# A change to a kernel

A Trainium2 kernel in raw Bass. Each change is traced through the code before it is run; then its result is given, and at the end why.

## The inputs

From the reference program:

~~~python
D_MODEL = 1024
BATCH = 1
SEQ = 256
DEPTH = 2
HG_HEADS = 4
HG_DK = 128
HG_DV = 128
HG_F = HG_HEADS * HG_DK
HG_V = HG_HEADS * HG_DV
HG_CHUNK = 64
SB_HEADS = 8
SB_DH = 64
SB_W = SB_HEADS * SB_DH
SB_BLOCK = 128
PEER_HEADS = 8
PEER_NKEYS = 128
PEER_N = PEER_NKEYS * PEER_NKEYS
PEER_DKEY = 128
PEER_TOPK = 16
PEER_TOK_BLOCK = 16
DN_ALPHA = (2.0 * DEPTH) ** 0.25
DN_BETA = (8.0 * DEPTH) ** -0.25
LN_EPS = 1e-5
RMS_EPS = 1e-6
IN_SIZES = (HG_F, HG_F, HG_V, HG_V, SB_W, SB_W, SB_W, D_MODEL, D_MODEL)
IN_WIDTH = sum(IN_SIZES)
IN_SPLITS = tuple(int(s) for s in np.cumsum(IN_SIZES)[:-1])
GRID_W = 64
CTX_LEN = 256
N_MIXERS = 2
N_HEADS = 16
N_KV_HEADS = 4
HEAD_DIM = D_MODEL // N_HEADS
GROUP = N_HEADS // N_KV_HEADS
Q_DIM = N_HEADS * HEAD_DIM
KV_DIM = N_KV_HEADS * HEAD_DIM
WINDOW = 128
BLOCK = 128
ROPE_THETA = 10000.0
ROPE_QUARTER = HEAD_DIM // 4
CONV_WIDTH = 3
D_FF = 2816
N_MOD = 9
NEG_INF = -1e30
HALF_STEP = 0.5
_drawn_inputs = setup_inputs
def setup_inputs(seed=0):
    out = dict(first_inputs(seed))
    for name, value in second_inputs(seed + 1).items():
        if name != "x":
            out[name + "_2"] = value
    return out
def setup_inputs(seed=0):
    import zlib
    import numpy as np
    out = dict(_drawn_inputs(seed))
    spreads = {}
    factors = {'b_ada': 4.563, 'lb_logits': 8.0, 'hg_norm_g': 32.316, 'attn_sink_2': 8.0}
    for name, (base, spread) in spreads.items():
        noise = np.random.default_rng([zlib.crc32(name.encode()), seed]).standard_normal(out[name].shape)
        drawn = base * np.exp(spread * noise) if base else spread * noise
        out[name] = jnp.asarray(drawn.astype(out[name].dtype))
    for name, factor in factors.items():
        out[name] = (out[name] * factor).astype(out[name].dtype)
    return out
~~~

## The kernel

This version passes the check below. Parts that the changes do not touch are left out, as marked.

~~~python
import math
from contextlib import ExitStack
import numpy as np
import concourse.bass as bass
from concourse import mybir
F32 = mybir.dt.float32
U32 = mybir.dt.uint32
F32R = mybir.dt.float32r
ALU = mybir.AluOpType
ACT = mybir.ActivationFunctionType
AX_X = mybir.AxisListType.X
P = 128
D = 1024
KC = D // P
# ... lines 15 to 39 left out
LEVELS = (64, 32, 16, 8, 4, 2, 1)
# ... lines 41 to 45 left out
        self.sem = sem
        self.base = 0
    def at(self, k):
        return self.base + k
# ... lines 50 to 55 left out
        self.count.base = self.n
# ... lines 57 to 92 left out
class WeightStream:
# ... lines 94 to 109 left out
    def group(self, after=0):
        at = self.now + after
# ... lines 112 to 124 left out
        at = g.starts(t, 2 * half)
# ... lines 126 to 137 left out
    def feed(self, sp, f=0, n=None):
        g = self.group()
        n = g.n if n is None else n
# ... lines 141 to 160 left out
    def first_tile(self, g):
        return (g, 0) + g.place(0, 0) if g is not None and g.split else None
    def split_hi(self, act, tile, quarters=range(QUARTERS)):
        if tile is None:
# ... lines 165 to 173 left out
    def split_lo(self, dve, tile, quarters=range(QUARTERS)):
        if tile is None:
            return
        g, t, parity, _ = tile
# ... lines 178 to 186 left out
        parity, at = g.place(j, turn)
# ... lines 188 to 215 left out
        unit, at = 2 * t + c0 // 4, c0 % 4
# ... lines 217 to 222 left out
def _build(nc, ctx, a, out):
# ... lines 224 to 236 left out
    ident = sb("ident", [P, P])
    tri = sb("tri", [P, P])
    before = sb("before", [P, P])
    before_neg = sb("before_neg", [P, P])
    ones = sb("ones", [P, P])
    level_mask = sb("level_mask", [P, len(LEVELS) + 1, P], U32)
    iota16 = sb("iota16", [P, TOPK])
    vcol = sb("vcol", [P, 4, P])
# ... lines 245 to 257 left out
    ps = ctx.enter_context(nc.psum_tensor("ps", [P, 4, 1024], F32))
# ... lines 259 to 277 left out
    def carve(*shapes, of=None):
        whole = arena if of is None else of
        at, out_ = 0, []
# ... lines 281 to 304 left out
    act_ready = signal("act_ready")
# ... lines 306 to 345 left out
    merged = signal("merged")
    merged_rounded = signal("merged_rounded")
    merged_split = signal("merged_split")
    ln_variance = signal("ln_variance_made")
# ... lines 350 to 407 left out
        at = MOD_BESIDE * l
# ... lines 409 to 433 left out
    with nc.Block(no_gpsimd_drain=True) as block:
        @block.sync
        def _(sp):
# ... lines 437 to 453 left out
            small(ident[:], a["k_ident"])
# ... lines 455 to 461 left out
        def _(pe):
            pe.wait_ge(loaded.sem, loaded.base)
            for g, n in enumerate(group_rows):
                pe.transpose(ps[:, 0, g * P:g * P + n], vrows[0:n, g, :], ident[0:n, 0:n]) \
                    .then_inc(pe_done.sem, 1)
        @block.scalar
        def _(act):
            act.wait_ge(vec_ready.sem, vec_ready.at(1))
            for k, at in enumerate((V_C, V_C2, V_CCTX)):
                ins = act.activation(cond[:, :, k], vcol[:, 0, at:at + 8], ACT.Silu)
            ins.then_inc(act_ready.sem, 1)
        @block.vector
        def _(dve):
# ... lines 475 to 478 left out
            for g, n in enumerate(group_rows):
                ins = dve.tensor_copy(vcol[:, g, 0:n], ps[:, 0, g * P:g * P + n])
# ... lines 481 to 485 left out
            v.link(dve.tensor_tensor(lbcol[:, 1, 0, :], vcol[:, 3, V_LB:V_LB + 4],
                                     vcol[:, 3, V_LB + 4:V_LB + 8], ALU.subtract))
# ... lines 488 to 523 left out
    def project_features(pe, t, bank, x_parts, j=None, turn=None, arrive=None):
        g = weights.group()
        last = sum(g.each) - 1
        if j is None:
            j, turn = t % 2, t // 2
        for start, n, parts in weights.sections(pe, t, j, turn):
            if arrive is not None:
# ... lines 531 to 560 left out
    def project_tokens(pe, t, place, x_parts, arrive=None):
        g = weights.group()
        last = sum(g.each) - 1
        for start, n, parts in weights.sections(pe, t, t % 2, t // 2):
            if arrive is not None:
# ... lines 566 to 578 left out
    def split_ahead(act=None, dve=None, tile=None, quarters=range(QUARTERS)):
        if not weights.group().split:
            return
        if act is not None:
            weights.split_hi(act, weights.next_tile(*tile), quarters)
        if dve is not None:
# ... lines 585 to 596 left out
    def ada_modulation(l):
        n = ADA_FIRST
        dst, bias = adacol[:, l, :], vcol[:, 0, V_BADA + 48 * l:V_BADA + 48 * (l + 1)]
# ... lines 600 to 602 left out
        with nc.Block(no_gpsimd_drain=True) as block:
            @block.sync
            def _(sp):
                weights.feed(sp)
                for dst, src in ((tri, "k_tri"), (before, "k_before"), (before_neg, "k_before_neg"),
                                 (level_mask, "k_levels")):
# ... lines 609 to 612 left out
            def _(pe):
# ... lines 614 to 619 left out
                def turn_tokens():
                    pe.wait_ge(tokens_loaded.sem, 16)
                    for t in range(TT):
                        for c in range(KC):
                            at = c % 4 * SEQ + t * P
                            mm = pe.transpose(ps[:, 2 + c // 4, at:at + P],
                                              x_tok[:, t, c * P:(c + 1) * P], ident[:])
# ... lines 627 to 682 left out
                    dve.wait_ge(pair_modulated.sem, pair_modulated.at(pair + 1))
                    at = slice(2 * pair, 2 * pair + 2)
                    v.link(dve.tensor_copy(hT_hi[:, at, :], full[:, at, :]))
                    dve.tensor_tensor(hT_lo[:, at, :], full[:, at, :], hT_hi[:, at, :].bitcast(F32),
                                      ALU.subtract).then_inc(pair_split.sem, 1)
                    if pair + 1 < KC // 2:
                        weights.split_lo(dve, split_first, (pair + 1,))
            split_base = pair_split.base
            cols_ready.base += 1
            pe_done.base += 1
            pair_modulated.base += KC // 2
            pair_split.base += KC // 2
            def arrive(pe, pair):
                pe.wait_ge(pair_split.sem, split_base + pair + 1)
            return arrive
        return register
    def context_norm(scale, shift, gain, full, experts, heads):
        normed = y_tok
        with nc.Block(no_gpsimd_drain=True) as block:
            fetching(block, experts, heads)
            @block.tensor
            def _(pe):
                for t in range(TT):
                    pe.wait_ge(act_ready.sem, act_ready.at(2 + t))
                    for c in range(KC):
                        mm = pe.transpose(ps[:, t, c * P:(c + 1) * P],
                                          normed[:, t, c * P:(c + 1) * P], ident[:])
                    mm.then_inc(pe_done.sem, 1)
            @block.scalar
            def _(act):
                s_ = Steps(act, act_step)
                for t in range(TT):
                    s_.link(act.activation(normed[:, t, :], z_tok[:, t, :], ACT.Square,
                                           accum_out=stat[:, t:t + 1]))
                act.activation(stat[:, 2:4], stat[:, 0:2], ACT.Sqrt, bias=eps[:], scale=1.0 / D) \
                   .then_inc(act_ready.sem, 1)
                act.wait_ge(vec_ready.sem, vec_ready.at(1))
                for t in range(TT):
                    act.activation(normed[:, t, :], z_tok[:, t, :], ACT.Copy,
                                   scale=stat[:, 4 + t:5 + t]).then_inc(act_ready.sem, 1)
                act.wait_ge(cols_ready.sem, cols_ready.at(1))
                for t in range(TT):
                    act.wait_ge(pe_done.sem, pe_done.at(t + 1))
                    for c in range(KC):
                        act.activation(full[:, c, t * P:(t + 1) * P], ps[:, t, c * P:(c + 1) * P],
                                       ACT.Identity, bias=shift(c), scale=scol[:, c:c + 1])
            @block.vector
            def _(dve):
                dve.scalar_tensor_tensor(out=scol[:], in0=scale, scalar=1.0, in1=gain,
                                         op0=ALU.add, op1=ALU.mult).then_inc(cols_ready.sem, 1)
                if heads:
                    experts.use(dve, 0, 0, 2)
                dve.wait_ge(act_ready.sem, act_ready.at(1))
                dve.reciprocal(stat[:, 4:6], stat[:, 2:4]).then_inc(vec_ready.sem, 1)
                for head in range(heads):
                    experts.use(dve, head, 0 if head else 2, TOPK)
        experts.end_phase(heads)
        cols_ready.base += 1
        pe_done.base += 2
        act_ready.base += 3
        vec_ready.base += 1
    def broadcast_row(pe, column, unit):
        for c in range(KC):
# ... lines 746 to 751 stand in the diff
        tokens = {4: ia, 6: vb}
        n = 7
        with nc.Block(no_gpsimd_drain=True) as block:
            @block.sync
            def _(sp):
                weights.feed(sp)
            arrive = entry(block) if entry else None
            @block.tensor
            def _(pe):
                for t in range(n):
                    unit_wait(pe, t % 2, t // 2)
                    if t in (4, 5, 6):
                        project_tokens(pe, t, tiles_of(t % 2), hT)
                    else:
                        project_features(pe, t, blocks_of(t % 2), hT, arrive=None if t else arrive)
                if l == 0:
                    pe.wait_ge(late_loaded.sem, 16 * 5)
            @block.scalar
            def _(act):
                for t in range(n):
                    split_ahead(act=act, tile=(t, t % 2, t // 2))
                    if t == 1:
                        product_wait(act, t)
                        act.activation(sg.rearrange("p h t -> p (h t)"), ps[:, t % 2, :], ACT.Sigmoid)
                        act.activation(km.rearrange("p h t -> p (h t)"), ps[:, t % 2, :],
                                       ACT.Sigmoid, scale=-1.0).then_inc(unit_free[t % 2].sem, 1)
                    elif t == 3:
                        act.wait_ge(forget_scaled.sem, forget_scaled.at(1))
                        act.activation(sg.rearrange("p h t -> p (h t)"),
                                       sg.rearrange("p h t -> p (h t)"), ACT.Ln) \
                           .then_inc(forget_logged.sem, 1)
                    elif t == 5:
                        product_wait(act, t)
                        act.activation(ga.rearrange("p t n -> p (t n)"), ps[:, t % 2, :],
                                       ACT.Sigmoid).then_inc(act_ready.sem, 1)
            @block.vector
            def _(dve):
                def scale_gates():
                    unit_wait(dve, 1, 1)
                    for h in range(HG_HEADS):
                        dve.tensor_scalar(km[:, h, :], km[:, h, :], lbcol[:, l, 1, h:h + 1], None,
                                          ALU.mult)
                    for h in range(HG_HEADS):
                        ins = dve.tensor_scalar(sg[:, h, :], sg[:, h, :], lbcol[:, l, 1, h:h + 1],
                                                lbcol[:, l, 0, h:h + 1], ALU.mult, ALU.add)
                    ins.then_inc(forget_scaled.sem, 1)
                if l:
                    renew(dve, Steps(dve, vec_step), 1)
                for t in range(n):
                    split_ahead(dve=dve, tile=(t, t % 2, t // 2))
                    if t == 0:
                        for ap in cleared:
                            dve.memset(ap, 0.0)
                        beside_columns(dve, Steps(dve, vec_step))
                    if t == 1:
                        continue
                    if t == 2:
                        scale_gates()
                    if t == 4:
                        dve.wait_ge(forget_logged.sem, forget_logged.at(1))
                        for h in range(HG_HEADS):
                            for m in range(TT):
                                b = h * TT + m
# ... lines 815 to 927 left out
    def mixers(l, qa, sg, km, ia, ga, oaT, tmp, beside, stick):
# ... lines 929 to 932 left out
        with nc.Block(no_gpsimd_drain=True) as block:
# ... lines 934 to 937 left out
            def _(pe):
# ... lines 939 to 985 left out
                for h in range(HG_HEADS):
                    for t in range(TT):
                        mm = pe.transpose(ps[:, 0, h * SEQ + t * P:h * SEQ + (t + 1) * P],
                                          o[:, t, h * P:(h + 1) * P], ident[:])
# ... lines 990 to 1005 left out
            def _(dve):
# ... lines 1007 to 1009 left out
                def take(n):
                    dve.wait_ge(pe_done.sem, pe_done.at(n + 1))
                    mask = level_mask[:, n, :].unsqueeze(1).to_broadcast([P, blocks, P])
# ... lines 1013 to 1074 left out
                for part in range(2):
                    for h in range(HG_HEADS):
                        gain = vcol[:, 3, V_HGG + 4 * l + h:V_HGG + 4 * l + h + 1]
# ... lines 1078 to 1120 left out
    def merge(block, l, oaT, obT, gates):
# ... lines 1122 to 1124 left out
        def _(sp):
            load_rows(sp, l, 0)
            weights.feed(sp)
        @block.tensor
        def _(pe):
            broadcast_row(pe, lambda c: adacol[:, l, 16 + c:17 + c], 2).then_inc(gate_row_made.sem, 1)
            for k, src in enumerate((oaT, obT)):
                if k:
                    pe.wait_ge(gate_row_kept.sem, gate_row_kept.at(1))
                project_features(pe, k, lambda b, k=k: ps[:, 2 * k + b // 4,
                                                          b % 4 * SEQ:(b % 4 + 1) * SEQ], src)
        @block.scalar
        def _(act):
            act.wait_ge(gate_row_made.sem, gate_row_made.at(1))
            act.copy(rows[:, 0, :], ps[:, 2, :]).then_inc(gate_row_kept.sem, 1)
            for t in range(2):
                split_ahead(act=act, tile=(t, t, 0))
            for pair in range(KC // 2):
                at = slice(2 * pair, 2 * pair + 2)
                act.wait_ge(merged.sem, merged.at(pair + 1))
                act.activation(hT_hi[:, at, :], own[:, at, :], ACT.Copy) \
                   .then_inc(merged_rounded.sem, 1)
        @block.vector
        def _(dve):
            v = Steps(dve, vec_step)
            def split(pair):
                at = slice(2 * pair, 2 * pair + 2)
                dve.wait_ge(merged_rounded.sem, merged_rounded.at(pair + 1))
                dve.tensor_tensor(hT_lo[:, at, :], own[:, at, :], hT_hi[:, at, :].bitcast(F32),
                                  ALU.subtract).then_inc(merged_split.sem, 1)
            split_ahead(dve=dve, tile=(0, 0, 0))
            product_wait(dve, 0)
            v.link(dve.tensor_tensor(own.rearrange("p (u b) t -> p u (b t)", u=2),
                                     own.rearrange("p (u b) t -> p u (b t)", u=2),
                                     ps[:, 0:2, :], ALU.mult))
            split_ahead(dve=dve, tile=(1, 1, 0), quarters=range(HI_EARLY))
            product_wait(dve, 1)
            for pair in range(KC // 2):
                at = slice(2 * pair, 2 * pair + 2)
                src = ps[:, 2 + pair // 2, pair % 2 * 512:(pair % 2 + 1) * 512]
                v.link(dve.tensor_tensor(other[:, at, :], other[:, at, :],
                                         src.rearrange("p (b t) -> p b t", t=SEQ), ALU.mult))
                dve.tensor_tensor(own[:, at, :], own[:, at, :], other[:, at, :], ALU.add) \
                   .then_inc(merged.sem, 1)
                if pair:
                    split(pair - 1)
                if pair == 2:
                    split_ahead(dve=dve, tile=(1, 1, 0), quarters=range(HI_EARLY, QUARTERS))
            split(KC // 2 - 1)
        split_base = merged_split.base
        for signal_ in (merged, merged_rounded, merged_split):
            signal_.base += KC // 2
        gate_row_made.base += 1
        gate_row_kept.base += 1
        weights.end()
        def ready(pe, pair):
            pe.wait_ge(merged_split.sem, split_base + pair + 1)
        return ready
    def output_projection(block, l, ready, scale, shift, full):
        weights.begin(f"o{l}")
        gain, offset = ln_cols(V_LNG, 1, l, 0), ln_cols(V_LNB, 2, l, 0)
        normed = y_tok
        @block.sync
        def _(sp):
# ... lines 1189 to 1194 stand in the diff
                at = c % 4 * SEQ + t * P
                return pe.transpose(ps[:, 2 + c // 4, at:at + P],
                                    normed[:, t, c * P:(c + 1) * P], ident[:])
# ... lines 1198 to 1209 stand in the diff
            split_ahead(act=act, tile=(0, 0, 0))
            for t in range(TT):
                split_ahead(act=act, tile=(1, 1, 0), quarters=range(t, 1 + t * (HI_EARLY - 1)))
                act.wait_ge(ln_variance.sem, ln_variance.at(t + 1))
                act.activation(stat[:, 4 + t:5 + t], stat[:, 2 * t + 1:2 * t + 2], ACT.Sqrt,
                               bias=ln_eps[:]).then_inc(ln_rooted.sem, 1)
            split_ahead(act=act, tile=(1, 1, 0), quarters=range(HI_EARLY, QUARTERS))
            act.wait_ge(cols_ready.sem, cols_ready.at(1))
            for pair in range(KC // 2):
                act.wait_ge(pair_turned.sem, pair_turned.at(pair + 1))
                for c in (2 * pair, 2 * pair + 1):
                    ins = act.activation(full[:, c, :],
                                         ps[:, 2 + c // 4, c % 4 * SEQ:(c % 4 + 1) * SEQ],
                                         ACT.Identity, bias=bcol[:, c:c + 1],
                                         scale=scol[:, c:c + 1])
                ins.then_inc(pair_modulated.sem, 1)
        @block.vector
        def _(dve):
            v = Steps(dve, vec_step)
            def residual(t, k):
                cols = slice(k * 512, (k + 1) * 512)
                v.link(dve.tensor_tensor(y_tok[:, t, cols], ps[:, k, t * 512:(t + 1) * 512],
                                         rows[:, 0, cols], ALU.mult))
                v.link(dve.scalar_tensor_tensor(out=x_tok[:, t, cols], in0=x_tok[:, t, cols],
                                                scalar=DN_ALPHA, in1=y_tok[:, t, cols],
                                                op0=ALU.mult, op1=ALU.add))
                at = 16 + 12 * t + 6 * k
                v.tick(dve.bn_stats(stat[:, at:at + 6], x_tok[:, t, cols]))
            split_ahead(dve=dve, tile=(0, 0, 0))
            v.tick(dve.scalar_tensor_tensor(out=bcol[:], in0=scale, scalar=1.0, in1=offset,
                                            op0=ALU.add, op1=ALU.mult))
            v.link(dve.scalar_tensor_tensor(out=scol[:], in0=scale, scalar=1.0, in1=gain,
                                            op0=ALU.add, op1=ALU.mult))
            dve.tensor_tensor(bcol[:], bcol[:], shift, ALU.add).then_inc(cols_ready.sem, 1)
            product_wait(dve, 0)
            for t in range(TT):
                residual(t, 0)
            for t in range(TT):
                if t:
                    product_wait(dve, 1)
                else:
                    dve.wait_ge(first_summed.sem, first_summed.at(1))
                residual(t, 1)
                v.wait()
                dve.bn_aggr(stat[:, 2 * t:2 * t + 2], stat[:, 16 + 12 * t:28 + 12 * t]) \
                   .then_inc(ln_variance.sem, 1)
                if t == 0:
                    split_ahead(dve=dve, tile=(1, 1, 0), quarters=(0,))
                dve.wait_ge(ln_rooted.sem, ln_rooted.at(t + 1))
                v.link(dve.reciprocal(stat[:, 8 + t:9 + t], stat[:, 4 + t:5 + t]))
                for part in range(1 + t):
                    n = D // (1 + t)
                    cols = slice(part * n, (part + 1) * n)
                    dve.tensor_scalar(normed[:, t, cols], x_tok[:, t, cols],
                                      stat[:, 2 * t:2 * t + 1], stat[:, 8 + t:9 + t],
                                      ALU.subtract, ALU.mult).then_inc(x_normed.sem, 1)
            for pair in range(KC // 2):
                dve.wait_ge(pair_modulated.sem, pair_modulated.at(pair + 1))
                at = slice(2 * pair, 2 * pair + 2)
                v.link(dve.tensor_copy(hT_hi[:, at, :], full[:, at, :]))
                dve.tensor_tensor(hT_lo[:, at, :], full[:, at, :], hT_hi[:, at, :].bitcast(F32),
                                  ALU.subtract).then_inc(pair_split.sem, 1)
                if pair + 1 < QUARTERS:
                    split_ahead(dve=dve, tile=(1, 1, 0), quarters=(pair + 1,))
# ... lines 1274 to 1282 left out
        ln_variance.base += TT
# ... lines 1284 to 1293 left out
    def ln_cols(at, group, l, k):
        first = at + (2 * l + k) * KC
        return vcol[:, group, first:first + KC]
    def peer_queries(block, l, hf_tok, pqT, keys, keysT, sc, arrive):
# ... lines 1298 to 1307 left out
        def _(pe):
# ... lines 1309 to 1311 left out
            def turn_keys(pe, pair):
# ... lines 1313 to 1316 left out
                for h in range(PEER_HEADS):
                    mm = pe.transpose(ps[:, 2, h * P:(h + 1) * P], keys[:, h, :], ident[:])
# ... lines 1319 to 1447 left out
    def peer_select(l, sc, best, bestf, cand, pos, p12, eq, sel, steps, bend, index, gate, experts,
# ... lines 1449 to 1469 left out
        with nc.Block(no_gpsimd_drain=True) as block:
# ... lines 1471 to 1489 left out
            def _(dve):
# ... lines 1491 to 1570 left out
                dst, bias = modcol[:, l, 72 - 4 * tiles:], vcol[:, 1 + l, V_BMOD + 72 - 4 * tiles:V_BMOD + 72]
# ... lines 1572 to 1587 left out
    class Experts:
# ... lines 1589 to 1680 left out
        def shared_cells(self, act, q, turn):
# ... lines 1682 to 1687 left out
            for r in range(SHARED):
                k = r * SHARE + SHARED_AT
                act.activation(self.diagonals[:, r, :], ident[:], ACT.Copy,
# ... lines 1691 to 1725 left out
            dve.tensor_tensor(self.acts, self.acts, self.gate.rearrange("p t h k -> p (t h k)"),
                              ALU.mult).then_inc(acts_weighed.sem, 1)
            dve.wait_ge(acts_weighed.sem, acts_weighed.at(1))
        def end(self):
            assert self.done == HEADS
            row_used.base += self.vector_before(HEADS * TOPK)
            row_summed.base += self.tensor_before(HEADS * TOPK)
            diagonal_made.base += self.tensor_before(HEADS * TOPK)
            cells_kept.base += HEADS - self.helped
            dots_kept.base += HEADS
            dots_bent.base += 1
            acts_weighed.base += 1
            tile_in_psum.base += HEADS // PEER_HEADS + (0 if self.own_last else 1)
            for s_ in range(GR):
                row_landed[s_].base += 16 * HEADS * TOPK // GR
    def fetching(block, experts, heads):
        if experts is not None:
            @block.gpsimd
            def _(gp):
                experts.fetch(gp, heads)
    def renew(dve, v, t):
        v.link(dve.tensor_tensor(x_tok[:, t, :], y_tok[:, t, :], rows[:, 1, :], ALU.mult))
        v.link(dve.tensor_tensor(x_tok[:, t, :], x_tok[:, t, :], rows[:, 2, :], ALU.add))
    def close_layer(l, experts):
        last = l == DEPTH - 1
        first, heads = experts.done, HEADS - experts.done
        late = max(first, HEADS - PEER_HEADS)
        looped = late - first
        normed = y_tok
        modulated = parts[:, 2048:4096].rearrange("p (c t) -> p c t", t=SEQ)
        ahead = weights.first_tile(weights.group())
        pairs = KC // 2
        later_units = (2 if last else 3, 1)
        def turned_place(t, c):
            if t == 0:
                return ps[:, 0, c * P:(c + 1) * P]
            at = c // 2 % 2 * 512 + c % 2 * P
            return ps[:, later_units[c // 4], at:at + P]
        summed_at, normed_at, turned_at, split_at = (24, 26, 28, 29) if last else (27, 28, 29, 30)
        if last:
            scale, shift = mod_cols(0, 1, 0), lambda c: modcol[:, 0, c, 0:1]
        else:
            scale, shift = adacol[:, 1, 8:16], lambda c: bcol[:, c:c + 1]
        with nc.Block(no_gpsimd_drain=True) as block:
            fetching(block, experts, heads)
            @block.sync
            def _(sp):
                load_rows(sp, l, 1)
            @block.tensor
            def _(pe):
                broadcast_row(pe, lambda c: adacol[:, l, 40 + c:41 + c], 3).then_inc(pe_done.sem, 1)
                if looped:
                    experts.shared_rows(pe, first, 0, True)
                    with pe.Fori(1, looped) as i:
                        experts.shared_rows(pe, first, i, False)
                for q in range(late, HEADS):
                    experts.shared_rows(pe, q, 0, q == late)
                    if q == turned_at:
                        pe.wait_ge(x_normed.sem, x_normed.at(1))
                        for c in range(KC):
                            mm = pe.transpose(turned_place(0, c), normed[:, 0, c * P:(c + 1) * P], ident[:])
                        mm.then_inc(turned.sem, 1)
                    if last and q == HEADS - 2:
# ... lines 1789 to 1800 stand in the diff
                def root_of_variance(t):
                    act.wait_ge(ln_variance.sem, ln_variance.at(t + 1))
                    act.activation(stat[:, 4 + t:5 + t], stat[:, 2 * t + 1:2 * t + 2], ACT.Sqrt,
                                   bias=ln_eps[:]).then_inc(ln_rooted.sem, 1)
                def root_of_squares(t):
                    act.wait_ge(x_renewed.sem, x_renewed.at(t + 1))
                    s_.link(act.activation(modulated[:, :, t * P:(t + 1) * P],
                                           x_tok[:, t, :].rearrange("p (c n) -> p c n", n=P),
                                           ACT.Square, accum_out=stat[:, 40 + t:41 + t]))
                    act.activation(stat[:, 42 + t:43 + t], stat[:, 40 + t:41 + t], ACT.Sqrt,
                                   bias=eps[:], scale=1.0 / D).then_inc(x_rooted.sem, 1)
                def modulate(t, c):
                    return act.activation(modulated[:, c, t * P:(t + 1) * P],
                                          turned_place(t, c), ACT.Identity, bias=shift(c), scale=scol[:, c:c + 1])
                if looped:
                    experts.bend(act)
                load_root_table(act)
                act.wait_ge(pe_done.sem, pe_done.at(1))
                act.copy(rows[:, 0, :], ps[:, 3, :]).then_inc(gate_row_kept.sem, 1)
                if looped:
                    act.wait_ge(acts_weighed.sem, acts_weighed.at(1))
                    experts.shared_cells(act, first, 0)
                    with act.Fori(1, looped) as i:
                        experts.shared_cells(act, first, i)
                for q in range(late, HEADS):
                    experts.shared_cells(act, q, 0)
                    if q == late:
                        weights.split_hi(act, ahead)
                    if q == summed_at + 1:
                        root_of_variance(0)
                    if last and q == normed_at + 1:
                        root_of_squares(0)
                    if q == turned_at + 1:
                        act.wait_ge(cols_ready.sem, cols_ready.at(1))
                        act.wait_ge(turned.sem, turned.at(1))
                        for c in range(KC):
                            s_.tick(modulate(0, c))
                        s_.wait()
                        act.activation(hT_hi[:, :, 0:P], modulated[:, :, 0:P], ACT.Copy) \
                           .then_inc(act_ready.sem, 1)
                root_of_variance(1)
                if last:
                    act.wait_ge(gate_row_made.sem, gate_row_made.at(1))
                    act.wait_ge(gate_used.sem, gate_used.at(1))
                    act.copy(rows[:, 0, :], ps[:, 0, :])
                    root_of_squares(1)
                for pair in range(pairs):
                    act.wait_ge(pair_turned.sem, pair_turned.at(pair + 1))
                    modulate(1, 2 * pair)
                    modulate(1, 2 * pair + 1).then_inc(pair_modulated.sem, 1)
            @block.vector
            def _(dve):
                v = Steps(dve, vec_step)
                def columns_in():
                    if last:
                        gate_columns(dve, mod_cols(0, 2, 0), gain_cols(0, 1), 0.5)
                        dve.scalar_tensor_tensor(out=scol[:], in0=scale, scalar=1.0,
                                                 in1=gain_cols(0, 0), op0=ALU.add, op1=ALU.mult) \
                           .then_inc(cols_ready.sem, 1)
                        return
                    v.link(dve.scalar_tensor_tensor(out=bcol[:], in0=scale, scalar=1.0,
                                                    in1=ln_cols(V_LNB, 2, l, 1),
                                                    op0=ALU.add, op1=ALU.mult))
                    v.link(dve.tensor_tensor(bcol[:], bcol[:], adacol[:, 1, 0:8], ALU.add))
# ... lines 1865 to 1872 left out
                def variance(t):
# ... lines 1874 to 1877 left out
                    dve.bn_aggr(stat[:, 2 * t:2 * t + 2], stat[:, 16 + 12 * t:28 + 12 * t]) \
                       .then_inc(ln_variance.sem, 1)
# ... lines 1880 to 1975 left out
        ln_variance.base += TT
# ... lines 1977 to 2018 left out
                with_last(11, dve, tile)
        experts.end_phase(heads)
        act_ready.base += 11
        units_used(11)
        weights.end()
    def token_gate_up(block, name, hff, silu, prod, entry):
        weights.begin(f"gu_{name}")
        @block.sync
        def _(sp):
            weights.feed(sp)
        arrive, row_kept = entry(block)
        @block.tensor
        def _(pe):
            def tile(t, j, turn):
                unit_wait(pe, j, turn)
                if isinstance(t, int) and t == 1:
                    row_kept(pe)
                project_features(pe, t, blocks_of(j), hT, j, turn,
                                 arrive if isinstance(t, int) and t == 0 else None)
            in_pairs(11, pe, tile, 1)
        @block.scalar
        def _(act):
            def tile(t, j, turn):
                split_ahead(act=act, tile=(t, j, turn))
                product_wait(act, t)
                unit_wait(act, j, turn)
                act.activation(silu[:, j, :], ps[:, j, 0:512], ACT.Silu) \
                   .then_inc(act_ready.sem, 1)
            with_last(11, act, tile)
        @block.vector
        def _(dve):
            v = Steps(dve, vec_step)
            start = v.n
            def tile(t, j, turn):
                split_ahead(dve=dve, tile=(t, j, turn))
                dve.wait_ge(act_ready.sem, act_ready.at(1) + t)
                at = bass.ds(t * 512, 512)
                dve.tensor_tensor(prod[:, j, :], silu[:, j, :], ps[:, j, 512:1024],
                                  ALU.mult).then_inc(unit_free[j].sem, 1)
                dve.wait_ge(unit_free[j].sem, turn + unit_free[j].at(2))
                v.n = start + t
                v.link(dve.tensor_copy(hff[0][:, at], prod[:, j, :]))
                dve.tensor_tensor(hff[1][:, at], prod[:, j, :], hff[0][:, at].bitcast(F32),
                                  ALU.subtract).then_inc(hidden_made.sem, 1)
            with_last(11, dve, tile)
            vec_step.base = start + 11
        act_ready.base += 11
        hidden_made.base += 11
        units_used(11)
        weights.end()
    def gate_columns(dve, gate, gain, weight):
        dve.scalar_tensor_tensor(out=bcol[:], in0=gate, scalar=weight, in1=gain,
                                 op0=ALU.mult, op1=ALU.mult).then_inc(gate_columns_made.sem, 1)
    def gate_row(pe):
        pe.wait_ge(gate_columns_made.sem, gate_columns_made.at(1))
        broadcast_row(pe, lambda c: bcol[:, c:c + 1], 3).then_inc(pe_done.sem, 1)
    def squares(act, g, width):
        act.wait_ge(unit_free[g % 2].sem, unit_free[g % 2].at(2 + g // 2))
        for t in range(TT):
            act.activation(rows[:, 1 + t, 0:width], y_tok[:, t, g * width:(g + 1) * width],
                           ACT.Square, accum_out=stat[:, 32 + 4 * t + g:33 + 4 * t + g])
    def token_norm(parts_y, scale, shift, gain, full, gate):
        normed = y_tok
        def register(block):
# ... lines 2083 to 2103 stand in the diff
                    root_of_sums(act)
                weights.split_hi(act, split_first, range(HI_EARLY, QUARTERS))
                s_ = Steps(act, act_step)
                for t in range(TT):
                    if parts_y:
                        act.wait_ge(x_added.sem, x_added.at(t + 1))
                    s_.link(act.activation(rows[:, 1 + t, :], x_tok[:, t, :], ACT.Square,
                                           accum_out=stat[:, 8 + t:9 + t]))
                    act.activation(stat[:, 10 + t:11 + t], stat[:, 8 + t:9 + t], ACT.Sqrt,
                                   bias=eps[:], scale=1.0 / D).then_inc(x_rooted.sem, 1)
                act.wait_ge(cols_ready.sem, cols_ready.at(1))
                for pair in range(KC // 2):
                    act.wait_ge(pair_turned.sem, pair_turned.at(pair + 1))
                    for c in (2 * pair, 2 * pair + 1):
                        ins = act.activation(full[:, c, :],
                                             ps[:, 2 + c // 4, c % 4 * SEQ:(c % 4 + 1) * SEQ],
                                             ACT.Identity, bias=shift(c), scale=scol[:, c:c + 1])
                    ins.then_inc(pair_modulated.sem, 1)
                act.wait_ge(gate_row_made.sem, gate_row_made.at(1))
                act.copy(rows[:, 0, :], ps[:, 1, :]).then_inc(gate_row_kept.sem, 1)
            @block.vector
            def _(dve):
                v = Steps(dve, vec_step)
                if parts_y:
                    sum_squares(dve, parts_y)
                gate_columns(dve, *gate)
                dve.scalar_tensor_tensor(out=scol[:], in0=scale, scalar=1.0, in1=gain,
                                         op0=ALU.add, op1=ALU.mult).then_inc(cols_ready.sem, 1)
                if parts_y:
                    add_scaled(dve, v)
                for t in range(TT):
                    dve.wait_ge(x_rooted.sem, x_rooted.at(t + 1))
                    v.link(dve.reciprocal(stat[:, 12 + t:13 + t], stat[:, 10 + t:11 + t]))
                    for part in range(1 + t):
                        n = D // (1 + t)
                        dve.tensor_scalar(normed[:, t, part * n:(part + 1) * n],
                                          x_tok[:, t, part * n:(part + 1) * n],
                                          stat[:, 12 + t:13 + t], None, ALU.mult) \
                           .then_inc(x_normed.sem, 1)
                for pair in range(KC // 2):
                    dve.wait_ge(pair_modulated.sem, pair_modulated.at(pair + 1))
                    at = slice(2 * pair, 2 * pair + 2)
                    v.link(dve.tensor_copy(hT_hi[:, at, :], full[:, at, :]))
                    dve.tensor_tensor(hT_lo[:, at, :], full[:, at, :], hT_hi[:, at, :].bitcast(F32),
                                      ALU.subtract).then_inc(pair_split.sem, 1)
                weights.split_lo(dve, split_first, range(LO_EARLY, QUARTERS))
            split_base, kept_base = pair_split.base, gate_row_kept.base
            if parts_y:
                sums_done()
            gate_columns_made.base += 1
            cols_ready.base += 1
            gate_row_made.base += 1
            gate_row_kept.base += 1
            x_rooted.base += TT
            x_normed.base += 1 + TT
            for signal_ in (pair_turned, pair_modulated, pair_split):
                signal_.base += KC // 2
            def arrive(pe, pair):
                pe.wait_ge(pair_split.sem, split_base + pair + 1)
            def row_kept(pe):
                pe.wait_ge(gate_row_kept.sem, kept_base + 1)
            return arrive, row_kept
        return register
    def load_root_table(act):
# ... lines 2168 to 2176 left out
    def sum_squares(dve, parts_y):
        sums = stat[:, 32:40].rearrange("p (t g) -> p t g", g=4)[:, :, 0:parts_y]
# ... lines 2179 to 2336 left out
    def context_add(parts_y, experts, heads, taken=0):
        with nc.Block(no_gpsimd_drain=True) as block:
# ... lines 2339 to 2345 left out
            def _(dve):
                v = Steps(dve, vec_step)
                sums = stat[:, 32:40].rearrange("p (t g) -> p t g", g=4)[:, :, 0:parts_y]
# ... lines 2349 to 2366 left out
    def finish(parts_y):
        with nc.Block(no_gpsimd_drain=True) as block:
# ... lines 2369 to 2372 left out
            def _(dve):
                sum_squares(dve, parts_y)
# ... lines 2375 to 2385 left out
    def gain_cols(l, k):
        at = V_NG + (l * 6 + k) * KC
        return vcol[:, 3, at:at + KC]
# ... lines 2389 to 2391 left out
    def enter(parts_y, l, k, gain, weight):
        (full,) = carve((KC, SEQ))
        return token_norm(parts_y, mod_cols(l, k + 1, 0), lambda c: modcol[:, l, k * KC + c, 0:1],
                          gain_cols(l, gain), full,
                          (mod_cols(l, k + 2, 0), gain_cols(l, gain + 1), weight))
    def ffn(name, parts_y, l, k, gain):
# ... lines 2398 to 2400 left out
        with nc.Block(no_gpsimd_drain=True) as block:
            entry = entered if parts_y is None else enter(parts_y, l, k, gain, 0.5)
# ... lines 2403 to 2412 left out
    def conv_tap(k, c):
        if k == 2:
            return vcol[:, 1, 72 + c:73 + c]
        at = V_CW + k * KC + c
        return vcol[:, 3, at:at + 1]
# ... lines 2418 to 2609 left out
    def context_keys(h, kz, vz, kzT, experts, heads):
        weights.begin("kv_z")
        with nc.Block(no_gpsimd_drain=True) as block:
# ... lines 2613 to 2617 left out
            def _(pe):
# ... lines 2619 to 2621 left out
                for c in range(4):
                    for t in range(TT):
                        mm = pe.transpose(ps[:, 1, c * SEQ + t * P:c * SEQ + (t + 1) * P],
                                          kz[:, t, 2 * c:2 * c + 2, :], ident[:])
# ... lines 2626 to 2655 left out
    def queries_and_keys(block, qk, rot, vx, qkT, cos, sin, tmp, band, sink, entry):
# ... lines 2657 to 2664 left out
        def turn_heads(pe, first):
            for c in range(4):
                for t in range(TT):
                    h = first + 2 * c
                    mm = pe.transpose(ps[:, 2, c * SEQ + t * P:c * SEQ + (t + 1) * P],
                                      rot[:, t, h:h + 2, :], ident[:])
# ... lines 2671 to 2742 left out
    def window_attention(block, qkT, rot, rotate_late, kzT, vx, vz, s, pT, band, sink, less_sink):
# ... lines 2744 to 2747 left out
        def _(pe):
            def scores(k):
# ... lines 2750 to 2766 left out
                for e in range(2):
                    mm = pe.matmul(bank[e][:, at:at + P], ident[:], band[:, t, :],
                                   start=False, stop=True, skip_group_check=True)
                mm.then_inc(scored.sem, 1)
            def turn(k):
                for e in range(2):
# ... lines 2773 to 2775 left out
                    for c in range(4):
                        mm = pe.transpose(ps[:, 2, e * 512 + c * P:e * 512 + (c + 1) * P],
                                          s[:, k % 2, e, c * P:(c + 1) * P], ident[:])
# ... lines 2779 to 2794 left out
            def turn_late(t):
# ... lines 2796 to 2798 left out
                for c in range(4):
                    mm = pe.transpose(late[:, c * P:(c + 1) * P], rot[:, t, 8 + 2 * c:10 + 2 * c, :],
                                      ident[:])
# ... lines 2802 to 2903 left out
    for l in range(DEPTH):
# ... lines 2905 to 2913 left out
        at = 4 * ADA_FIRST
        own = (12 - ADA_FIRST, 0, adacol[:, l, at:48].unsqueeze(2),
               vcol[:, 0, V_BADA + 48 * l + at:V_BADA + 48 * (l + 1)])
        if l == 0:
            beside = SideModulation(1, [own, (ADA_FIRST, 0, adacol[:, 1, 0:at].unsqueeze(2),
                                              vcol[:, 0, V_BADA + 48:V_BADA + 48 + at])])
        else:
            beside = SideModulation(3, [own, (MOD_BESIDE, 1, modcol[:, 1, 0:4 * MOD_BESIDE],
                                              vcol[:, 2, V_BMOD:V_BMOD + 4 * MOD_BESIDE])])
# ... lines 2923 to 2933 left out
        _, gates = carve((4096,), (2 * KC, SEQ))
# ... lines 2935 to 3050 left out
~~~

## The check

Each version is built for the chip and then run in the instruction-level simulator with its race detector on. The run must end, and the outputs must be finite and agree with the reference within bounds. A version can fail by a data race, a semaphore race, a deadlock, NaN or inf, wrong values, a read of memory that it has not written, or a refusal by the build. The simulator fills memory that was never written with NaN and refuses most reads of bytes that still belong to an earlier tile. The race detector takes semaphore waits and drains, with what follows from them, as order. Queue order serves between TensorE's matmuls and transposes, except in the row-tile case below; on another engine it does not order a compute instruction's write after an earlier compute instruction's read, whatever the distance. It also counts as data races, when nothing orders them, two engines on one PSUM bank and 32-partition quadrant, reads included; two matmuls from different row tiles of one tiling mode into one bank and quadrant; and two Pool instructions in which different Q7 cores both read or both write the same 16 partitions, the cores being counted from each operand's start partition. A wait on an engine's compute instruction covers its earlier compute instructions. Most reads of SBUF or PSUM bytes last written under another tensor's name are refused, padding included.

## Change 1, to the kernel above

~~~diff
--- before.py
+++ after.py
@@ -746,6 +746,11 @@
             mm = pe.matmul(ps[:, unit, c * P:(c + 1) * P], column(c).to_broadcast([P, P]), ident[:],
                            start=True, stop=True)
         return mm
+    def keep_busy(pe, n, to=None):
+        to = ps[:, 0, 0:256] if to is None else to
+        for _ in range(n):
+            pe.matmul(to, ident[:], vcol[:, 0:2, :].rearrange("p g n -> p (g n)"),
+                      start=True, stop=True)
     def input_projection(l, qa, sg, km, ia, ga, qb, kb, vb, B, cleared, beside_columns, entry):
         weights.begin(f"in{l}")
         flat = {0: qa, 2: qb, 3: kb}
@@ -1189,6 +1194,8 @@
             weights.feed(sp)
         @block.tensor
         def _(pe):
+            pe.wait_ge(merged.sem, merged.base - KC // 2 + 1)
+            keep_busy(pe, 4)
             project_tokens(pe, 0, tiles_of(0), hT, arrive=ready)
             project_by_token(pe, 1, tiles_of(1), hT, first_summed)
             def turn(t, c):
@@ -1198,12 +1205,14 @@
             pe.wait_ge(x_normed.sem, x_normed.at(1))
             for c in range(KC):
                 turn(0, c)
+            keep_busy(pe, 4)
             for pair in range(KC // 2):
                 if pair % 2 == 0:
                     pe.wait_ge(x_normed.sem, x_normed.at(2 + pair // 2))
                 for c in (2 * pair, 2 * pair + 1):
                     mm = turn(1, c)
                 mm.then_inc(pair_turned.sem, 1)
+            keep_busy(pe, 3)
         @block.scalar
         def _(act):
             load_root_table(act)
@@ -1789,12 +1798,14 @@
                         pe.wait_ge(gate_columns_made.sem, gate_columns_made.at(1))
                         pe.wait_ge(act_ready.sem, act_ready.at(1))
                         broadcast_row(pe, lambda c: bcol[:, c:c + 1], 0).then_inc(gate_row_made.sem, 1)
+                keep_busy(pe, 10, ps[:, 1, 256:512])
                 for pair in range(pairs):
                     if pair % 2 == 0:
                         pe.wait_ge(x_normed.sem, x_normed.at(2 + pair // 2))
                     for c in (2 * pair, 2 * pair + 1):
                         mm = pe.transpose(turned_place(1, c), normed[:, 1, c * P:(c + 1) * P], ident[:])
                     mm.then_inc(pair_turned.sem, 1)
+                keep_busy(pe, 3, ps[:, 1, 256:512])
             @block.scalar
             def _(act):
                 s_ = Steps(act, act_step)
@@ -2083,21 +2094,26 @@
             split_first = weights.first_tile(weights.group()) if parts_y else None
             @block.tensor
             def _(pe):
+                if parts_y:
+                    keep_busy(pe, 4)
                 pe.wait_ge(gate_columns_made.sem, gate_columns_made.at(1))
                 broadcast_row(pe, lambda c: bcol[:, c:c + 1], 1).then_inc(gate_row_made.sem, 1)
                 def turn(t, c):
                     at = c % 4 * SEQ + t * P
                     return pe.transpose(ps[:, 2 + c // 4, at:at + P],
                                         normed[:, t, c * P:(c + 1) * P], ident[:])
+                keep_busy(pe, 4)
                 pe.wait_ge(x_normed.sem, x_normed.at(1))
                 for c in range(KC):
                     turn(0, c)
+                keep_busy(pe, 2)
                 for pair in range(KC // 2):
                     if pair % 2 == 0:
                         pe.wait_ge(x_normed.sem, x_normed.at(2 + pair // 2))
                     for c in (2 * pair, 2 * pair + 1):
                         mm = turn(1, c)
                     mm.then_inc(pair_turned.sem, 1)
+                keep_busy(pe, 2)
             @block.scalar
             def _(act):
                 if parts_y:
~~~

### Trace

1. The hunks in order.
 - `keep_busy`: defines n matmuls, stationary `ident[:]`, moving `vcol[:, 0:2, :]` (256 fp32 columns), into `to`, by default `ps[:, 0, 0:256]`.
 - `output_projection`, start: a wait on `merged`, then 4 matmuls into unit 0.
 - `output_projection`, later: 4 matmuls after `turn(0, c)` and 3 after the last pair.
 - `close_layer`: 10 matmuls before the t=1 transposes and 3 after them, into `ps[:, 1, 256:512]`.
 - `token_norm`: 4 (only with `parts_y`), 4, 2 and 2 matmuls into unit 0.
 No semaphore increment is added.

2. Bank map. `ps` is `[P, 4, 1024]` fp32, so each partition holds 16 KiB, all eight banks. Unit u covers banks 2u and 2u+1. The default target is bank 0, columns 0 to 255. `ps[:, 1, 256:512]` is the upper half of bank 2. All rows are written, so all four quadrants are touched.

3. Operand legality. Both operands are fp32 in SBUF with 128 partitions. The output is 256 fp32 columns, 1 KiB, inside one bank. `start=True, stop=True` makes each matmul a whole group. By the Trainium skill's PSUM page, a first matmul clears bits over its bank but leaves other bytes alone, so completed values beside it survive.

4. Is all of `vcol[:, 0:2, :]` written? The fill is `dve.tensor_copy(vcol[:, g, 0:n], ...)` with n from `group_rows`, whose values are left out. The printed uses of group 0 are three 8-column vectors and 96 columns of `V_BADA`, 120 together. Those of group 1 are 72 for `V_BMOD`, 8 for the conv tap and, by the indexing in `ln_cols`, up to 32 for `V_LNG`, at most 112 together. Columns 120 to 127 and 240 to 255 of the moving operand therefore have no visible consumer, and may have no writer. This is a real suspicion of an unwritten read, but `group_rows` is unseen, so it stays undecided.

5. The wait `merged.base - KC // 2 + 1`. `merge` advances `merged.base` by 4 when it is traced, and `ready` is its result, so the new wait targets old base + 1, the first of four increments. DVE reaches that increment after its multiply from `ps[:, 0:2, :]`, which is linked by `v.link`. The bank 0 read is complete before the four matmuls. The wait is reachable because the PE work that those increments need, the two merge products included, is queued earlier on the PE.

6. Do the later `output_projection` fillers hit a reader of bank 0? `residual(t, 0)` reads `ps[:, 0, t * 512:(t + 1) * 512]`: bank 0 for t=0 and bank 1 for t=1. Both precede the first `x_normed` increment on DVE. The PE has waited for `x_normed.at(1)`, and a wait on an engine's compute instruction covers its earlier compute instructions. ACT's modulation reads units 2 and 3, banks 4 to 7. `residual(t, 1)` reads unit 1. No overlap with bank 0 is left.

7. `token_norm`. Its gate row sits in unit 1 and its transposes in units 2 and 3; ACT reads those. The printed DVE work reads SBUF. Bank 0 is then taken over by the following projection on the same PE queue. The printed `sum_squares` head reads `stat`; its remainder is left out. No conflict is visible here.

8. `close_layer`, placements for t=1. `at = c // 2 % 2 * 512 + c % 2 * P` and the unit is `later_units[c // 4]`.
 - c=0, 1: unit 2 or 3, columns 0 and 128, first bank of that unit.
 - c=2, 3: the same unit, columns 512 and 640, second bank.
 - c=4: c//4=1, unit 1; 4//2%2=0, column 0, bank 2.
 - c=5: unit 1, column 128, bank 2.
 - c=6, 7: unit 1, columns 512 and 640, bank 3.
 So pair 2 occupies bank 2, columns 0 to 255. The filler takes bank 2, columns 256 to 511: disjoint bytes in the same bank and quadrants.

9. Who reads bank 2 when the last filler runs? For pair 2, ACT does `act.wait_ge(pair_turned.sem, pair_turned.at(pair + 1))`, that is at(3), then `modulate(1, 4)` and `modulate(1, 5)`, which read `turned_place(1, c)` in bank 2. The PE increments `pair_turned` to at(3) after the c=5 transpose, goes straight to c=6 and c=7 in bank 3, increments to at(4), then issues `keep_busy(pe, 3, ps[:, 1, 256:512])`.

10. Does anything make the PE wait for ACT there? The only waits in that PE loop are on `x_normed`, at pair 0 (at(2)) and pair 2 (at(3)). Both come from normalisation, before the reads. `pair_modulated`, which ACT raises after its reads, is not waited on between the last transpose and the three matmuls. The order PE to ACT exists through `pair_turned`; the reverse order does not.

11. Could separate columns excuse it? The Trainium skill's PSUM page says that a TensorE write and a ScalarE read of one bank and quadrant collide even at disjoint columns, and that hardware does not arbitrate. The check likewise counts two engines on one bank and quadrant, reads included. Before the change pair 3 sat in bank 3, so the PE never returned to bank 2 behind ACT; the layout gives each pair a bank of its own. The new matmuls break that separation.

12. The preceding ten fillers also write bank 2, ahead of `x_normed.at(2)`. The accumulator placement of `shared_rows` and the DVE reads of it lie in left-out lines, so whether they collide too is not decided here.

13. Weighing. The trailing fillers in `close_layer` against `modulate(1, 4)` and `modulate(1, 5)` form an unordered PE write and ACT read of bank 2, in every layer and on every schedule as far as ordering goes. The possible unwritten tail columns of `vcol` would be met earlier, in layer 0's output projection, but depend on an unseen constant. The waits show no cycle. The forecast is a data race by PSUM bank conflict, with an unwritten read as the main alternative.

Verdict before the run: it fails with a data race (chance of passing: 7 in 100).

### Result

The version read memory that it had not written, or went out of bounds.

~~~text
RuntimeError: Attempt to read data for sbuf tensor vcol (id: 21) accessed memory that's partially uninitialized
~~~

## Trying a fix

Step 4 found it: the message's `vcol` is the moving operand `vcol[:, 0:2, :]` of `keep_busy`, likely its unfilled tail columns. Filler must read written columns; `ident[:]` qualifies. Steps 9 and 10 give a second fault, in bank 2: only `pair_modulated.at(3)` orders `modulate(1, 5)` first.

~~~diff
--- before.py
+++ after.py
@@ -750,6 +750,6 @@
         to = ps[:, 0, 0:256] if to is None else to
         for _ in range(n):
-            pe.matmul(to, ident[:], vcol[:, 0:2, :].rearrange("p g n -> p (g n)"),
-                      start=True, stop=True)
+            for at in (0, P):
+                pe.matmul(to[:, at:at + P], ident[:], ident[:], start=True, stop=True)
     def input_projection(l, qa, sg, km, ia, ga, qb, kb, vb, B, cleared, beside_columns, entry):
         weights.begin(f"in{l}")
@@ -1806,4 +1806,5 @@
                         mm = pe.transpose(turned_place(1, c), normed[:, 1, c * P:(c + 1) * P], ident[:])
                     mm.then_inc(pair_turned.sem, 1)
+                pe.wait_ge(pair_modulated.sem, pair_modulated.at(3))
                 keep_busy(pe, 3, ps[:, 1, 256:512])
             @block.scalar
~~~

`ident` is fully loaded and already serves as a moving operand in `broadcast_row`; two matmuls of 128 columns cover the same 256. The new wait needs only `pair_turned.at(3)`, raised earlier on the PE, so it closes no cycle and orders the ACT reads of bank 2. The main risk is the ten earlier fillers in `close_layer`: left-out lines may place an expert accumulator or its reader in bank 2. Chance of passing: 69 in 100.

The patched version failed with a data race.

~~~text
PsumBankConflict: PSUM bank conflict (core 0): DVE READ(ps) and the earlier PE WRITE(ps) both use PSUM bank 2, partitions 0-31, and nothing orders them: the earlier instruction is PE instruction #3264 and engine DVE is only synchronized with PE instructions through #3254. Two engines may not access one 2048-byte PSUM bank within the same 32-partition quadrant at the same time, reads included and whether or not their bytes overlap (here partitions 0-127 on PE and 0-127 on DVE): the bank is one single-ported RAM per partition and the hardware does not arbitrate. On trn2 the NEFF runs to completion and NRT reports TRAINIUM_NC_ERROR_TYPE_PSUM_COLLISION (NRT_EXEC_COMPLETED_WITH_ERR, code 1004), a colliding read can return corrupted data and a colliding Activation or DVE write is mostly dropped; measured for every pairing of a PE write, an Activation read or write and a DVE read or write in one block, clean across quadrants and across banks. Order the two with a semaphore wait, or put them on different banks. (neuron-cc's scheduler fences such pairs, in a pass concourse does not run; Tile 
~~~

### A second try, on top of the first

The unwritten read of `vcol` is gone; the first patch fell short on a second fault it had hidden. The cut message names a DVE read of `ps` bank 2 and the earlier PE write #3264, while DVE is synchronised with the PE only through #3254. Among the added fillers only those of `close_layer` write bank 2. The trailing ones now wait, so likely the ten, sent straight after the last `shared_rows`, are meant: DVE is likely still reading the last expert sums, which step 12 left open. The change's line `keep_busy(pe, 10, ps[:, 1, 256:512])` has no wait before it. The PE needs proof that these reads ended. `x_normed.at(2)` supplies it, because the t=1 normalisation follows the finished sums. Another bank would rest on unseen placements, and bank 0 holds the gate row when `last`.

~~~diff
--- before.py
+++ after.py
@@ -1799,4 +1799,5 @@
                         pe.wait_ge(act_ready.sem, act_ready.at(1))
                         broadcast_row(pe, lambda c: bcol[:, c:c + 1], 0).then_inc(gate_row_made.sem, 1)
+                pe.wait_ge(x_normed.sem, x_normed.at(2))
                 keep_busy(pe, 10, ps[:, 1, 256:512])
                 for pair in range(pairs):
~~~

The fillers now start after DVE's first half of the t=1 normalisation, which needs the statistics of the whole row and so likely follows every DVE read of the expert sums. ACT reads bank 2 only after the later `pair_turned.at(3)`. The loop already waits for the same count at pair 0, so no new cycle arises. What remains is a conflict in bank 0 at a filler of `token_norm`, whose partners are partly unseen. Chance of passing: 82 in 100.

The patched version passed the check.

The passing run, not on a chip, confirms written operands and the added order together; no run tested the `pair_modulated` wait alone. That the ten fillers met DVE's reads was a guess at left-out lines. The first cause's "only `pair_modulated.at(3)`" is false: `at(4)`, for one, would order it too. Nor does that wait need only `pair_turned.at(3)`: ACT must first get through its earlier waits, such as the one on `ln_variance` in `root_of_variance(1)`; that none of them closes a cycle is shown by the run that ended, not by that sentence. Waiting for `x_normed.at(2)` orders more than likely needed, as `ln_variance.at(2)` comes sooner; it gives up the filler while the PE waits for the first half of the t=1 normalisation, and the ten fillers now come after that wait.

## Why change 1 failed

For the unwritten read the rule is the check's: every byte of a plain matmul's input operands must have been written, even if the result is thrown away. Before the change the printed code read `vcol` only in narrow named slices.

For the second fault the rule is the check's too: two engines on one PSUM bank and quadrant need an order between them, reads included and whatever the columns. Before the change, the t=1 transposes of `close_layer` wrote bank 2 only after a wait on `x_normed`, and the PE did not return to it behind ACT's reads of pair 2.

On a chip the stray columns would reach only filler output that the printed code overwrites and never uses, so for this fault only the checker objects (not run).

The trace in hindsight. Step 4 found the place, then closed with "so it stays undecided", and step 13 gave the verdict to a later fault. The slice `vcol[:, g, 0:n]` and `ident[0:n, 0:n]` show groups filled to their own n, and nothing printed clears or fills `vcol` to its full width. Leaving the point undecided gave the full slice more credit than the printed code supports. Step 13 even says that these columns are met earlier, yet ranks the later race first.

Steps 8 to 11 hold by the code: the trailing fillers share a bank with `modulate(1, 4)` and `modulate(1, 5)`, unordered. No run showed that race by itself, since the first run stopped before it and both patched versions had the wait on `pair_modulated`. Step 12 was right to leave the ten earlier fillers open. The run of the first patch reported DVE against the PE in bank 2, which likely is that case, and it passed once those fillers waited for `x_normed.at(2)`. The verdict's data race was thus real in kind, but stood behind the unwritten read.

To carry over. When dummy work reads a whole packed tensor that other code reads only in named slices, compare the columns its fill writes with the columns the new operand covers, even if the result is thrown away. Rank such a read by when it is met, ahead of a race that comes later. Then look for an order between each dummy write and every access by another engine, before or after it, to the same PSUM bank and quadrant.
